# A change to a kernel

A Trainium2 kernel in raw Bass. Each change is traced through the code before it is run; then its result is given, and at the end why.

## The inputs

From the reference program:

~~~python
D_MODEL = 1024
BATCH = 1
SEQ = 256
DEPTH = 2
DEC_BATCH = 1
DEC_SEQ = 64
PAST_LEN = 256
CHUNK = 64
D_PLE = 256
N_ATT = (DEPTH + 1) // 2
N_REC = DEPTH // 2
HEAD_DIM = 64
FOX_HEADS = 8
Q_BLOCK = 128
SWA_HEADS = 8
SWA_KV_HEADS = 2
SWA_GROUP = SWA_HEADS // SWA_KV_HEADS
WINDOW = 128
WINDOW_CHUNKS = WINDOW // CHUNK
ML_HEADS = 4
ML_QK = 128
ML_V = 256
D_FF = 4096
CONV_W = 3
EPS = 1e-6
NEG = -1e30
ATT_SIZES = (FOX_HEADS * HEAD_DIM, FOX_HEADS * HEAD_DIM, FOX_HEADS * HEAD_DIM, FOX_HEADS, SWA_HEADS * HEAD_DIM, SWA_KV_HEADS * HEAD_DIM, SWA_KV_HEADS * HEAD_DIM)
REC_SIZES = (ML_HEADS * ML_QK, ML_HEADS * ML_QK, ML_HEADS * ML_V, ML_HEADS, ML_HEADS, ML_HEADS * ML_V)
ATT_IN = 3 * FOX_HEADS * HEAD_DIM + FOX_HEADS + SWA_HEADS * HEAD_DIM + 2 * SWA_KV_HEADS * HEAD_DIM
REC_IN = 2 * ML_HEADS * ML_QK + 2 * ML_HEADS * ML_V + 2 * ML_HEADS
ATT_OUT = (FOX_HEADS + SWA_HEADS) * HEAD_DIM
REC_OUT = ML_HEADS * ML_V
~~~

The reference program's inputs, by name, type and shape:

~~~text
x_prompt: float32 [1, 256, 1024]
x_sample: float32 [1, 64, 1024]
p_prompt: float32 [2, 1, 256, 256]
p_sample: float32 [2, 1, 64, 256]
cache_fox_k: float32 [1, 1, 256, 8, 64]
cache_fox_v: float32 [1, 1, 256, 8, 64]
cache_fox_logf: float32 [1, 1, 256, 8]
cache_swa_k: float32 [1, 1, 128, 2, 64]
cache_swa_v: float32 [1, 1, 128, 2, 64]
state_mlstm_c: float32 [1, 1, 4, 128, 256]
state_mlstm_n: float32 [1, 1, 4, 128]
state_mlstm_m: float32 [1, 1, 4]
state_ffn_conv: float32 [2, 1, 2, 4096]
ln_mix_pre: float32 [2, 1024]
ln_mix_post: float32 [2, 1024]
ln_ffn_pre: float32 [2, 1024]
ln_ffn_post: float32 [2, 1024]
w_att_in: float32 [1, 1024, 2312]
fox_fb: float32 [1, 8]
swa_sink: float32 [1, 8]
w_att_out: float32 [1, 1024, 1024]
w_rec_in: float32 [1, 1024, 3080]
rec_ig_b: float32 [1, 4]
rec_fg_b: float32 [1, 4]
rec_norm: float32 [1, 1024]
w_rec_out: float32 [1, 1024, 1024]
w_ffn_up: float32 [2, 1024, 8192]
ffn_conv_w: float32 [2, 3, 4096]
ffn_conv_b: float32 [2, 4096]
w_ffn_down: float32 [2, 4096, 1024]
w_ple: float32 [2, 256, 1024]
w_ple_gate: float32 [2, 1024, 1024]
~~~

## The kernel

This version passes the check below. Parts that the changes do not touch are left out, as marked.

~~~python
from contextlib import ExitStack
import concourse.bass as bass
from concourse import mybir
ACT = mybir.ActivationFunctionType
ALU = mybir.AluOpType
F32 = mybir.dt.float32
F32R = mybir.dt.float32r
X = mybir.AxisListType.X
P = 128
D = 1024
KT = D // P
TP, TS = 256, 64
T = TP + TS
# ... lines 14 to 17 left out
NH = 8
# ... lines 19 to 21 left out
R = 4
# ... lines 23 to 28 left out
REC_AT = {unit: i for i, unit in enumerate(REC_UNITS)}
UNITS, at = {}, 0
for l, n_in in ((0, len(ATT_COLS)), (1, len(REC_COLS))):
    for name, n in ((f"in{l}", n_in), (f"out{l}", 8), (f"ple_a{l}", 1), (f"up{l}", 2 * FT), (f"down{l}", FT), (f"ple_b{l}", 1), (f"gate{l}", 8)):
        UNITS[name] = at
        at += n
N_UNITS = at
AHEAD = 3
FIRST = 2
# ... lines 38 to 44 stand in the diff
    for s in range(2, 6):
        e += [("PT", s), ("S", s + 1)]
        e += [("u", 2 * s + 7), ("norm", s + 1)] if s < 5 else [("norm", s + 1), ("u", 2 * s + 7)]
# ... lines 48 to 52 left out
def recurrent_events():
    def units(*at):
        return [("unit", i) for i in at]
    e = units(0, 1) + [("stats",)] + units(2) + [("narrow",)] + units(3, 4, 5, 6) + [("rows",)] + units(7)
    e += [("spread", h) for h in range(MH)] + units(8) + [("W", 0), ("ktok", 0)] + units(9) + [("W", 1), ("ktok", 1)] + units(10) + [("vtok", 0)] + units(11)
    e += [("Y", 0)] + units(12) + [("scale", 0), ("vtok", 1), ("W", 2), ("ktok", 2)] + units(13) + [("Y", 1), ("Cs", 0)] + units(14)
    e += [("scale", 1), ("heads", 0)] + units(15) + [("W", 3), ("ktok", 3)] + units(16) + [("vtok", 2), ("Cs", 1)] + units(17) + [("Y", 2)] + units(18)
    e += [("scale", 2), ("heads", 1)] + units(19) + [("Cs", 2)] + units(20) + [("vtok", 3)] + units(21) + [("Y", 3)] + units(22) + [("scale", 3), ("heads", 2)]
# ... lines 61 to 67 stand in the diff
        elif name == "PT":
            o += [("pt_e", i), ("pt_o", i), ("pt_s", i)]
        elif name == "PV":
# ... lines 71 to 73 left out
        elif name in ("par", "cache", "vt", "pe", "lf"):
# ... lines 75 to 98 left out
    return o + [("y", 0), ("y", 1), ("y", 2), ("gate1", 7), ("y", 3), ("y", 4), ("y", 5), ("y_end", 0)]
GROUPS = {key: n for n, key in enumerate(group_order())}
assert len(GROUPS) == len(group_order())
# ... lines 102 to 107 stand in the diff
    for n, key in enumerate(group_order()):
        b = fixed.get(key)
        if b is None:
# ... lines 111 to 114 left out
        previous.append(last.get(b))
# ... lines 116 to 125 left out
def encoder_step(nc, I, O):
    ctx = ExitStack()
    with ctx:
        def sb(name, shape, dt=F32):
            return ctx.enter_context(nc.sbuf_tensor(name, shape, dt))
        made = {}
        def sem(name):
            if name not in made:
                made[name] = ctx.enter_context(nc.semaphore(name))
            return made[name]
# ... lines 136 to 154 left out
        petok = scratch("petok", [P, 2, 3, 256])
        prow = scratch("prow", [P, 2, P])
        nrow = scratch("nrow", [P, 2, P])
        pef = scratch("pef", [P, 4, T])
        wnr = scratch("wnr", [P, 2, KT, 8])
        kcache = scratch("kcache", [P, 2, 512])
# ... lines 161 to 164 left out
        PTs = scratch("PTs", [P, 384])
# ... lines 166 to 190 left out
        vcache = scratch("vcache", [P, 2, 512])
        kcs = scratch("kcs", [P, P])
        vcs = scratch("vcs", [P, P])
        clf = scratch("clf", [P, 2, NH])
        sinkb = scratch("sinkb", [P, NH])
# ... lines 196 to 216 left out
        xT = sb("xT", [P, KT, T])
        hH = sb("hH", [P, KT, T], F32R)
        hL = sb("hL", [P, KT, T], F32R)
# ... lines 220 to 222 left out
        wh = sb("wh", [P, R, D], F32R)
        wl = sb("wl", [P, R, D], F32R)
# ... lines 225 to 235 left out
        NC = sb("NC", [P, 2, P])
# ... lines 237 to 244 left out
        ident = sb("ident", [P, P])
        ones = sb("ones", [P, P])
# ... lines 247 to 250 left out
        bcol = sb("bcol", [8, 4])
        sgb = us
        bank = [ctx.enter_context(nc.psum_tensor(f"bank{i}", [P, 512], F32)) for i in range(8)]
        raw_landed = [sem(f"raw_landed{i}") for i in range(R)]
        hi_ready, lo_ready, unit_used = sem("hi_ready"), sem("lo_ready"), sem("unit_used")
        bank_done = [sem(f"bank_done{i}") for i in range(8)]
        def gid(name, i=0):
            return GROUPS[name, i]
        def gbank(g):
            return bank[BANKS[g]]
        def done(g):
            return bank_done[BANKS[g]]
        READ = {}
        def read_by(name, signal, n, earlier=0):
            for i in range(n):
                READ[gid(name, i)] = (signal, earlier + i + 1)
        for n, i in enumerate((1, 0, 2, 3)):
# ... lines 268 to 274 stand in the diff
                                ("vtok", "vtok_read", 8), ("Y", "Yn", 12), ("Cs", "C_new", MH), ("Cp", "Cp", MH), ("heads", "mo_f", 8)):
            read_by(name, signal, n)
        for i in range(6):
            READ[gid("y", i)] = ("ytok", i + 1)
        for l in range(2):
            for name, signal, n in (("cs", "csT", 1), ("gate", "sigm", 8), ("out", "mixed", 8), ("down", "ffn_mixed", 8)):
                read_by(f"{name}{l}", signal, n, l * n)
            for n, i in enumerate((0, 1, 4, 5, 6, 7)):
                READ[gid(f"ple{l}", i)] = ("ple_sb", 6 * l + n + 1)
# ... lines 284 to 299 left out
        for gi in range(len(GROUPS)):
# ... lines 301 to 303 left out
        def bank_free(eng, g):
            if PREVIOUS[g] is not None:
                name, value = READ[PREVIOUS[g]]
                eng.wait_ge(sem(name), value)
        def bank_full(eng, g, it=0):
            signal, value = FULL[g]
            eng.wait_ge(signal, value + it)
        def y_columns(half):
            return slice(0, 512) if half == 0 else slice(512, 896)
        def x_added(eng, stage, j):
            eng.wait_ge(sem("x_vector"), KT * (NORMS[stage] // 2) + j + 1)
        def add_squares(eng, ops, stage):
            base = ADDED[stage][0] - 1
            for n, j in enumerate(ADDED[stage]):
                eng.wait_ge(sem("sq"), 8 * NORMS[stage] + j + 1)
                if n:
                    eng.wait_ge(sem("sq_added"), added(stage, n))
                ops.tensor_tensor(sqb[:, base, :], sqb[:, base, :], sqb[:, j, :], ALU.add).then_inc(sem("sq_added"), 1)
# ... lines 322 to 326 left out
        def _(sp):
            sp.dma_start(xtok[:, 0, :], I["x_prompt"][0, 0:P]).then_inc(sem("ld_x"), 16)
            sp.dma_start(xtok[:, 1, :], I["x_prompt"][0, P:TP]).then_inc(sem("ld_x"), 16)
            sp.dma_start(xtok[0:TS, 2, :], I["x_sample"][0]).then_inc(sem("ld_x"), 16)
            def col_unit(w, c):
                return w[:, c:c + P].rearrange("(k p) c -> p k c", p=P)
            def load(u, src):
                if u >= R:
# ... lines 335 to 343 stand in the diff
                ple = [I["w_ple"][l][:, i * 512:(i + 1) * 512].rearrange("(k p) c -> p k c", p=P) for i in range(2)]
                load(UNITS[f"ple_a{l}"], ple[0])
                u0 = UNITS[f"up{l}"]
                with sp.Fori(0, FT // 2) as it:
                    for s in range(4):
                        u = u0 + s
                        sp.wait_ge(lo_ready, it * 4 + (u - R + 1))
                        c = it * (2 * P) + (s // 2) * P + (s % 2) * FF
                        src = I["w_ffn_up"][l][:, bass.ds(c, P)].rearrange("(k p) c -> p k c", p=P)
                        dst = raw[:, u % R, :].rearrange("p (k c) -> p k c", k=KT)
                        sp.dma_start(dst, src).then_inc(raw_landed[u % R], 16)
                u0 = UNITS[f"down{l}"]
                with sp.Fori(0, KT) as it:
                    for s in range(4):
                        u = u0 + s
                        sp.wait_ge(lo_ready, it * 4 + (u - R + 1))
                        src = I["w_ffn_down"][l][s * D:(s + 1) * D, bass.ds(it * P, P)].rearrange("(k p) c -> p k c", p=P)
                        dst = raw[:, u % R, :].rearrange("p (k c) -> p k c", k=KT)
                        sp.dma_start(dst, src).then_inc(raw_landed[u % R], 16)
# ... lines 363 to 365 left out
            for half in range(2):
                c = y_columns(half)
                for t in range(3):
                    sp.wait_ge(sem("ytok"), 3 * half + t + 1)
                    dst = O["y_prompt"][0, t * P:t * P + P] if t < 2 else O["y_sample"][0]
                    sp.dma_start(dst[:, c], xtok[0:TOK[t][1], t, c]).then_inc(sem("y_stored"), 16)
            sp.wait_ge(sem("y_end"), 1)
            sp.dma_start(O["y_prompt"][0, :, 896:D].rearrange("(t p) c -> p t c", p=P), xtok[:, 0:2, 896:D]).then_inc(sem("y_stored"), 16)
            sp.wait_ge(sem("y_end"), 2)
            sp.dma_start(O["y_sample"][0, :, 896:D], xtok[0:TS, 2, 896:D]).then_inc(sem("y_stored"), 16)
            sp.wait_ge(sem("y_stored"), 16 * 8)
        @block.gpsimd
        def _(pool):
# ... lines 379 to 391 left out
            g.memset(ones[:], 1.0).then_inc(sem("const"), 1)
# ... lines 393 to 404 left out
            link(g.memset(selR[:].bitcast(F32), 0.0))
            g.memset(gp[:], 0.0).then_inc(sem("const2"), 1)
# ... lines 407 to 441 stand in the diff
                pool.dma_start(dst, src, allow_slow_non_contiguous=short_rows).then_inc(st, 16)
                n_st[0] += 1
            for l in range(2):
                if l == 0:
                    def spread_queries(s):
                        pool.wait_ge(sem("in_read0"), 3 + s if s < 4 else 7 + 3 * (s - 4))
# ... lines 448 to 450 left out
                    pool.wait_ge(sem("in_read0"), 1)
# ... lines 452 to 456 left out
                    pool.wait_ge(ld_band, 16 * 3)
# ... lines 458 to 469 left out
                else:
                    signal, value = FULL[gid("down0", 7)]
                    pool.wait_ge(signal, value)
                    g.memset(wide[:].bitcast(F32), 0.0)
                    g.memset(selM[:].bitcast(F32), 0.0).then_inc(sem("M_zero"), 1)
                    pool.dma_start(C[:, :, 0:DV], I["state_mlstm_c"][0, 0].rearrange("h k v -> k h v")).then_inc(sem("ld_state"), 16)
                    pool.dma_start(C[:, :, DV:DV + 1], I["state_mlstm_n"][0, 0].rearrange("h (k a) -> k h a", a=1),
                                   allow_slow_non_contiguous=True).then_inc(sem("ld_state"), 16)
                    pool.dma_start(m0[:], I["state_mlstm_m"][0].to_broadcast([P, MH])).then_inc(sem("ld_state"), 16)
# ... lines 479 to 492 left out
                    g.tensor_copy(MT[TS:P, 384:448], MT[TS:P, TS:P]).then_inc(sem("M_init"), 1)
# ... lines 494 to 548 left out
        def _(pe):
            mmul = nc.tensor.matmul
            trans = nc.tensor.transpose
            def block3(u, k, out, rh, rl, first, last, end):
# ... lines 553 to 556 left out
                if end:
                    m.then_inc(unit_used, 1)
            def unit(u, out, rh, rl, first=True, last=True, hook=None, it=0, ks=range(8)):
                if 0 in ks:
                    pe.wait_ge(lo_ready, it + (u + 1))
# ... lines 562 to 565 left out
            def ahead(us, gs, rh, rl, hi_wait, lo_wait, summed=None):
                for k in range(8):
                    hi_wait(k)
                    if summed and 2 <= k < DIRECT + 2:
                        pe.wait_ge(sem("sq"), 8 * NORMS[summed] + k - 1)
                        tile_sums(k - 2, k == 2)
                    for u, gi in zip(us, gs):
                        if k == 0:
                            bank_free(pe, gi)
                            pe.wait_ge(lo_ready, u + 1)
                        for w in (wh, wl):
                            mmul(gbank(gi)[:, 0:T], w[:, u % R, k * P:(k + 1) * P], rh[:, k, :], start=w is wh and k == 0, stop=False)
                    lo_wait(k)
                    for u, gi in zip(us, gs):
                        m = mmul(gbank(gi)[:, 0:T], wh[:, u % R, k * P:(k + 1) * P], rl[:, k, :], start=False, stop=k == 7)
                        if k == 7:
                            m.then_inc(unit_used, 1)
            def prenorm_waits(stage):
                return [lambda k: pe.wait_ge(sem("h_hi"), eights(stage, k)), lambda k: pe.wait_ge(sem("h_lo"), eights(stage, k))]
# ... lines 585 to 589 left out
            def stats(stage):
                base = ADDED[stage][0] - 1
                pe.wait_ge(sem("sq_added"), added(stage, len(ADDED[stage])))
                tile_sums(base, base == 0)
                pe.wait_ge(sem("sq"), 8 * NORMS[stage] + KT)
                tile_sums(KT - 1, False, True)
# ... lines 596 to 600 left out
            def rms_at(stage, at):
                return lambda k: spread_rms(stage) if k == at else None
# ... lines 603 to 608 left out
            pe.wait_ge(sem("pads"), 2)
            def parameters(i):
                l, rows = i // 2, (prow, nrow)[i % 2]
                n = (P, 96 + 8 * l)[i % 2]
                gi = gid("par", i)
                bank_free(pe, gi)
# ... lines 615 to 631 stand in the diff
                if l:
                    pe.wait_ge(sem("wide"), 1)
                else:
# ... lines 635 to 637 left out
                for k in range(KT):
                    mmul(out, weights[:, k, :], hH[:, k, :], start=k == 0, stop=False)
                    m = mmul(out, weights[:, k, :], hL[:, k, :], start=False, stop=k == KT - 1)
                m.then_inc(done(gi), 1)
            def in_unit(l, i, hook=None, ks=range(8)):
                gi = gid(f"in{l}", i)
                if 0 in ks:
                    bank_free(pe, gi)
                unit(UNITS[f"in{l}"] + i, gbank(gi)[:, 0:T], hH, hL, hook=hook, ks=ks)
            def out_block(l, i, at):
                gi, u = gid(f"out{l}", i), UNITS[f"out{l}"] + i
                pe.wait_ge(sem(f"o_lo{l}"), at + 1)
                if at == 0:
                    bank_free(pe, gi)
                    pe.wait_ge(lo_ready, u + 1)
                block3(u, K_ORDER[at] if l == 0 else at, gbank(gi)[:, 0:T], OH, OL, at == 0, at == 7, at == 7)
            def out_blocks(l, at):
# ... lines 655 to 667 stand in the diff
                        if i == 2:
                            pe.wait_ge(sem("ld_par1"), 16 * 8)
                        parameters(i)
                    elif name == "pe":
                        if i == 0:
                            pe.wait_ge(sem("ld_pe"), 64)
                        gi = gid("pe", i)
                        bank_free(pe, gi)
# ... lines 676 to 696 left out
            def turn_cache(j):
                gi = gid("cache", j)
                bank_free(pe, gi)
                if j == 4:
                    pe.wait_ge(sem("ld_band"), 16 * 3)
                else:
                    pe.wait_ge(sem("ld_cache"), 16 * 3)
# ... lines 704 to 715 left out
            def turn_tok(name, i):
# ... lines 717 to 719 left out
                pe.wait_ge(sem("in_read0"), (2 if i == 0 else 9 + 3 * (i - 1)) if name == "vt" else (1 if i == 0 else 8 + 3 * (i - 1)))
# ... lines 721 to 723 left out
            def scores(s):
# ... lines 725 to 727 left out
                if fox:
                    pe.wait_ge(sem("in_read0"), 8 + 3 * p)
                    if p == 0:
                        pe.wait_ge(sem("cache_read"), 5)
                        pe.wait_ge(sem("F_rows"), 1)
                        pe.wait_ge(sem("sel"), 2)
# ... lines 734 to 739 stand in the diff
                k = kT[:, p, :] if fox else kdup[:, p // 2, :]
                kc = kcT[:, p, :] if fox else kcdup[:, p // 2, :]
                w = kc.shape[1]
                if fox:
                    for t in range(2):
                        for half in range(2):
                            hf, h = 64 * half, 2 * p + half
                            mmul(bank[4 + half][:, t * P:t * P + (t + 1) * P], selR[hf:hf + 40, h:h + 1].to_broadcast([40, P]),
# ... lines 748 to 759 left out
                mmul(bank[6][:, w:w + TS], QB[:, s, :], k[:, TP:T], start=False, stop=True, skip_group_check=True).then_inc(sem("s_done"), 1)
            def turn_weights(s):
# ... lines 762 to 775 left out
                trans(gbank(gi)[:, n * P:(n + 1) * P], S_sb[:, b, 768 + n * P - 64:768 + n * P + 64], ident[:]).then_inc(done(gi), 1)
            def values(s):
# ... lines 778 to 791 left out
                if s == 0:
                    pe.wait_ge(sem("PT_zero"), 1)
# ... lines 794 to 811 left out
            def input_recurrent():
                for e in recurrent_events():
                    name, a = e[0], e[1:]
                    if name == "unit":
                        if a[0] == 0:
                            ahead([UNITS["in1"], UNITS["in1"] + 1], [gid("in1", 0), gid("in1", 1)], hH, hL, *prenorm_waits("mixpre1"))
# ... lines 818 to 871 left out
                        pe.wait_ge(sem("P"), h + 1)
# ... lines 873 to 899 left out
            for l in range(2):
# ... lines 901 to 957 left out
                for i in range(8):
# ... lines 959 to 963 left out
                    if i == 0:
                        gi = gid(f"cs{l}", 0)
                        bank_free(pe, gi)
                        trans(gbank(gi)[:, 0:P], cs[:].rearrange("p a j -> p (a j)"), ident[:]).then_inc(done(gi), 1)
# ... lines 968 to 1000 left out
        def _(act):
            A = nc.scalar.activation
            for i, nm in enumerate(("ln_mix_pre", "ln_mix_post", "ln_ffn_pre", "ln_ffn_post")):
                act.dma_start(nrow[64 + 8 * i:72 + 8 * i, 0, :], I[nm][0].rearrange("(j c) -> j c", c=P)).then_inc(sem("ld_norms0"), 16)
            act.dma_start(nrow[0:64, 0, :], I["state_ffn_conv"][0, 0].rearrange("r (j c) -> (r j) c", c=P)).then_inc(sem("ld_norms0"), 16)
            def hi(u, it=None):
                if it is None:
                    if u >= N_UNITS:
                        return
                    act.wait_ge(raw_landed[u % R], 16 * (u // R + 1))
                    if u >= R:
                        act.wait_ge(unit_used, u - R + 1)
                else:
                    act.wait_ge(raw_landed[u % R], it * 16 + 16 * (u // R + 1))
                    act.wait_ge(unit_used, it * 4 + (u - R + 1))
                A(wh[:, u % R, :], raw[:, u % R, :], ACT.Copy).then_inc(hi_ready, 1)
            def prenorm(l, j, col):
                A(hH[:, j, :], xT[:, j, :], ACT.Copy, scale=NC[:, l, col + j:col + j + 1]).then_inc(sem("h_hi"), 1)
                A(sqb[:, j, :], xT[:, j, :], ACT.Square).then_inc(sem("sq"), 1)
            def tok_copy(name, i):
# ... lines 1021 to 1025 left out
                A(dst[:, t:3, c:c + P], b[:, t * P:3 * P].rearrange("p (t c) -> p t c", c=P), ACT.Copy).then_inc(sem(f"{name}_read"), 1)
# ... lines 1027 to 1035 left out
            def pt_copy(s):
# ... lines 1037 to 1040 left out
                A(PTe[:], gbank(gi)[:, 0:384], ACT.Copy).then_inc(sem("pt_e"), 1)
# ... lines 1042 to 1044 left out
                A(PTs[:, 0:n * P], gbank(gi)[:, 0:n * P], ACT.Copy)
                A(PTs[TS:P, n * P:(n + 1) * P], gbank(gi)[TS:P, n * P:(n + 1) * P], ACT.Copy).then_inc(sem("pt_s"), 1)
            def o_hi(s):
                gi = gid("o", s)
                bank_full(act, gi)
# ... lines 1050 to 1066 stand in the diff
                A(wnH[:], wnr[:, 1], ACT.Copy).then_inc(sem("narrow_hi"), 1)
                for r0 in range(0, P, 32):
                    ins = A(selR[r0:r0 + 8, :], ident[0:8, 0:8], ACT.Copy)
# ... lines 1070 to 1077 stand in the diff
                    elif name == "S":
                        weights(i)
                        if i == 0:
                            act.wait_ge(sem("pe_f"), 4)
                            A(peH[:].rearrange("p a t -> p (a t)"), pef[:].rearrange("p a t -> p (a t)"), ACT.Copy).then_inc(sem("pe_hi"), 1)
                    elif name == "PT":
                        pt_copy(i)
                        if i == 1:
                            act.wait_ge(sem("lf_abs"), 1)
                            A(lfz[1], lfz[1], ACT.Exp, scale=-1.0).then_inc(sem("lf_exp"), 1)
                            act.wait_ge(sem("lf_exp"), 1)
                            A(lfz[1], lfz[1], ACT.Ln, bias=cst[0:8, 1:2]).then_inc(sem("lf_ln"), 1)
                        elif i == 2:
                            act.wait_ge(sem("Frow"), 1)
                            A(FrowR[0:8, :], Frow, ACT.Copy)
                            A(FrowR[64:72, :], Frow, ACT.Copy).then_inc(sem("Frow_hi"), 1)
# ... lines 1094 to 1097 left out
                    elif name == "narrow":
                        gi = gid("narrow0", 0)
                        bank_full(act, gi)
                        A(lfz[1], gbank(gi)[32:40, 0:T], ACT.Copy).then_inc(sem("z_parts"), 1)
                    elif name == "o":
                        o_hi(i)
            def input_recurrent():
# ... lines 1105 to 1110 left out
                A(selM[32:36, :], ident[0:4, 0:4], ACT.Copy).then_inc(sem("sel_M"), 1)
                for e in recurrent_events():
                    name, a = e[0], e[1:]
                    if name == "unit":
                        i = a[0]
                        hi(u0 + i + R)
                        if i == 3:
                            act.wait_ge(sem("lf_abs"), 2)
                            A(zl, zl, ACT.Exp, scale=-1.0).then_inc(sem("lf_exp"), 1)
                            act.wait_ge(sem("lf_exp"), 2)
                            A(zl, zl, ACT.Ln, bias=cst[0:4, 1:2]).then_inc(sem("lf_ln"), 1)
                        elif i == 4:
                            act.wait_ge(sem("mu_ready"), 1)
                            A(NM[0:4, :], mu, ACT.Copy, scale=-1.0).then_inc(sem("mu_hi"), 1)
# ... lines 1125 to 1128 left out
                    elif name == "rows":
                        act.wait_ge(sem("rows_read"), 1)
                        A(tokG[:, 0:2, 32:36], tokG[:, 0:2, 32:36], ACT.Exp, scale=-1.0)
                        A(tokG[TS:P, 2, 32:36], tokG[TS:P, 2, 32:36], ACT.Exp, scale=-1.0).then_inc(sem("m_scales"), 1)
# ... lines 1133 to 1158 left out
                    elif name == "vtok":
# ... lines 1160 to 1162 left out
                        A(Vaug[:, h, 0:2, 0:DV], gbank(gi)[:, :].rearrange("p (t c) -> p t c", t=2), ACT.Copy).then_inc(sem("vtok_read"), 1)
                        gi = gid("vtok", 2 * h + 1)
                        bank_full(act, gi)
                        A(Vaug[TS:P, h, 2, 0:DV], gbank(gi)[TS:P, 0:DV], ACT.Copy).then_inc(sem("vtok_read"), 1)
# ... lines 1167 to 1174 left out
                            A(Y[rows, h % 2, t, :], gbank(gi)[rows, 0:DV], ACT.Square, accum_out=yf["ss"][rows, h % 2, t:t + 1]).then_inc(sem("Yss"), 1)
                    elif name == "heads":
                        for v in range(2):
# ... lines 1178 to 1184 stand in the diff
                else:
                    input_recurrent()
                for i in range(8):
# ... lines 1188 to 1190 left out
                    A(mix[:, i, :], gbank(gi)[:, 0:T], ACT.Copy, scale=NC[:, l, 72 + i:73 + i]).then_inc(sem("mixed"), 1)
                    hi(UNITS[f"out{l}"] + i + R)
                def prompt_state(h):
                    gi = gid("Cp", h)
                    bank_full(act, gi)
                    A(Cp[:, h, :], gbank(gi)[:, 0:DV + 1], ACT.Copy).then_inc(sem("Cp"), 1)
                def ple_copy(i):
                    gi = gid(f"ple{l}", i)
                    bank_full(act, gi)
                    A(ple_a[:, i, :] if i < 2 else sqb[:, i, :], gbank(gi)[:, 0:T], ACT.Copy).then_inc(sem("ple_sb"), 1)
# ... lines 1201 to 1223 left out
                def ffn_round(it, first=False):
# ... lines 1225 to 1228 left out
                    for s in range(2):
# ... lines 1230 to 1240 left out
                        A(FH[:, bass.ds(j, 1), :].rearrange("p a t -> p (a t)"), fb[:, s, :], ACT.Copy).then_inc(sem(f"f_hi{l}"), 1)
# ... lines 1242 to 1245 left out
                for i in range(8):
                    for q in range(4):
                        if q == 3:
# ... lines 1249 to 1251 left out
                            A(mix[:, i, :], gbank(gi)[:, 0:T], ACT.Copy, scale=NC[:, l, 88 + i:89 + i]).then_inc(sem("ffn_mixed"), 1)
                        hi(u0 + 4 * i + q + R)
                def x_hi(i):
                    x_added(act, f"ffnpost{l}", i)
                    A(OH[:, i, :], xT[:, i, :], ACT.Copy).then_inc(sem("xs_hi"), 1)
# ... lines 1257 to 1263 left out
                for i in range(8):
# ... lines 1265 to 1273 left out
                    if l == 1 and i >= 6:
                        c = y_columns(i - 6)
                        for t, (_, n) in enumerate(TOK):
                            gi = gid("y", 3 * (i - 6) + t)
                            bank_full(act, gi)
                            A(xtok[0:n, t, c], gbank(gi)[0:n, 0:c.stop - c.start], ACT.Copy).then_inc(sem("ytok"), 1)
# ... lines 1280 to 1283 left out
        def _(dve):
            V = nc.vector
            def lo(u, it=None):
                if it is None:
                    if u >= N_UNITS:
                        return
                    dve.wait_ge(hi_ready, u + 1)
                else:
                    dve.wait_ge(hi_ready, it * 4 + (u + 1))
                V.tensor_tensor(wl[:, u % R, :], raw[:, u % R, :], wh[:, u % R, :].bitcast(F32), ALU.subtract).then_inc(lo_ready, 1)
            def prenorm_lo(stage, l, j, col):
                dve.wait_ge(sem("h_hi"), eights(stage, j))
                V.scalar_tensor_tensor(out=hL[:, j, :], in0=xT[:, j, :], scalar=NC[:, l, col + j:col + j + 1],
                                       in1=hH[:, j, :].bitcast(F32), op0=ALU.mult, op1=ALU.subtract).then_inc(sem("h_lo"), 1)
            def mean_square(stage):
                dve.wait_ge(sem("sq_sum"), NORMS[stage] + 1)
                V.tensor_scalar(ms[:], bank[4][:, 0:3], 1.0 / D, EPS, ALU.mult, ALU.add).then_inc(sem("ms"), 1)
# ... lines 1301 to 1330 left out
            def narrow_rows(z):
# ... lines 1332 to 1338 left out
                dve.wait_ge(sem("ld_bias"), 64)
                V.tensor_scalar(z[0], z[0], bcol[:, 0:1], None, ALU.add).then_inc(s, 1)
# ... lines 1341 to 1343 left out
            def in0_read(i):
                bank_full(dve, gid("in0", i))
                p, kind = (i - 6) // 3, (i - 6) % 3
                if i == 0:
                    scaled(0, i, kplain[:])
                elif i == 1:
                    scaled(0, i, sqb[:, 4, :])
                elif i < 6:
                    scaled(0, i, mix[:, 2 + i, :], factor=HD ** -0.5)
                elif kind == 0:
                    scaled(0, i, mix[:, p, :], factor=HD ** -0.5)
                else:
                    scaled(0, i, (kT, sqb)[kind - 1][:, p, :])
# ... lines 1357 to 1394 left out
            V.memset(xtok[TS:P, 2, :], 0.0).then_inc(sem("pads"), 1)
            V.memset(petok[TS:P, :, 2, :], 0.0).then_inc(sem("pads"), 1)
            def input_attention():
                def par_in(i):
                    bank_full(dve, gid("par", i))
                    n = (P, 96 + 8 * (i // 2))[i % 2]
                    V.tensor_copy((PC, NC)[i % 2][:, i // 2, 0:n], gbank(gid("par", i))[:, 0:n]).then_inc(sem("par_in"), 1)
                def sink_rows(half):
                    src = sinkb[:].rearrange("p (a b) -> p a b", b=2)[:, :, half:half + 1]
                    rows = slice(64 * half, 64 * half + 64)
                    V.tensor_copy(sink5[:, :, 2 * half:2 * half + 1], src)
                    V.tensor_copy(sink5[:, :, 2 * half + 1:2 * half + 2], src)
                    V.tensor_copy(sink5[rows, :, 4:5], src[rows]).then_inc(sem("sinks"), 1)
                    if half:
                        dve.wait_ge(sem("sinks"), 2)
                        V.tensor_scalar(nsink5[:].rearrange("p a b -> p (a b)"), sink5[:].rearrange("p a b -> p (a b)"), -1.0, None, ALU.mult).then_inc(sem("sinks"), 1)
# ... lines 1411 to 1454 stand in the diff
                        gi = gid("pe", i)
                        bank_full(dve, gi)
                        V.tensor_copy(pef[:, i, :], gbank(gi)[:, 0:T]).then_inc(sem("pe_f"), 1)
                    elif name == "cache":
                        cache_in(i)
                    elif name == "narrow":
# ... lines 1461 to 1466 stand in the diff
                                            peH[:].rearrange("p a t -> p (a t)").bitcast(F32), ALU.subtract).then_inc(sem("pe_split"), 1)
                        elif i == 2:
# ... lines 1469 to 1494 left out
            def sum_forget():
# ... lines 1496 to 1507 left out
                total(TP + PAST, TS, lfz[0][:, TP:T], Frow[:, TP + PAST - 1:TP + PAST]).then_inc(sem("Frow"), 1)
            def gate_rows():
# ... lines 1510 to 1518 left out
                V.tensor_scalar(zf, zf, bcol[0:4, 2:3], None, ALU.add).then_inc(s, 1)
# ... lines 1520 to 1523 left out
            def running_rows():
# ... lines 1525 to 1535 left out
                V.scalar_tensor_tensor(out=G[0:4, :], in0=zi, scalar=bcol[0:4, 1:2], in1=Brow, op0=ALU.add, op1=ALU.subtract).then_inc(step, 1)
# ... lines 1537 to 1627 left out
                        V.tensor_tensor(Pm[TS:P, h % 2, 384:448], gbank(gi)[TS:P, 384:448], Dm[TS:P, h, 384:448], ALU.mult).then_inc(sem("P"), 1)
# ... lines 1629 to 1750 left out
~~~

## The check

Each version is built for the chip and then run in the instruction-level simulator with its race detector on. The run must end, and the outputs must be finite and agree with the reference within bounds. A version can fail by a data race, a semaphore race, a deadlock, NaN or inf, wrong values, a read of memory that it has not written, or a refusal by the build. The simulator fills memory that was never written with NaN and refuses most reads of bytes that still belong to an earlier tile.

## Change 1, to the kernel above

~~~diff
--- before.py
+++ after.py
@@ -38,7 +38,7 @@
 WARM = 16
 K_ORDER = [4, 5, 6, 7, 0, 1, 2, 3]
 def attention_events():
-    e = [("cache", 4), ("u", 4), ("pe", 0), ("pe", 1), ("par", 0), ("u", 5),
+    e = [("u", 4), ("u", 5), ("cache", 4), ("pe", 0), ("pe", 1), ("par", 0),
          ("S", 0), ("pe", 2), ("pe", 3), ("vt", 0), ("norm", 0), ("u", 6), ("PT", 0), ("cache", 0), ("cache", 1),
          ("S", 1), ("par", 2), ("par", 3), ("u", 7), ("norm", 1), ("PV", 0), ("narrow", 0), ("cache", 2), ("cache", 3), ("o", 0), ("u", 8),
          ("PT", 1), ("S", 2), ("u", 9), ("norm", 2), ("PV", 1), ("vt", 1), ("lf", 0), ("o", 1), ("u", 10)]
@@ -61,7 +61,7 @@
     e += units(23) + [("Cs", 3)]
     return e + [("out", 0), ("out", 1), ("heads", 3)] + [("out", k) for k in range(2, 6)]
 def group_order():
-    o = [("x", 0), ("x", 1), ("par", 1)] + [("x", j) for j in range(2, KT)] + [("in0", i) for i in range(4)]
+    o = [("par", 1)] + [("x", j) for j in range(KT)] + [("in0", i) for i in range(4)]
     for name, i in attention_events():
         if name == "u":
             o.append(("in0", i))
@@ -102,6 +102,8 @@
 def group_banks():
     fixed = {("pt_e", 7): 4, ("pt_o", 7): 5, ("pt_s", 7): 6}
     fixed.update({("o", s): 7 for s in range(8)})
+    fixed.update({("x", j): 4 + j % 4 for j in range(KT)})
+    fixed.update({("in0", 4): 6, ("in0", 5): 7})
     fixed.update({(f"ple{l}", i): 4 + i for l in range(2) for i in (2, 3)})
     upper = ("rows", "spread", "W", "Y", "Cs")
     banks, turn, last, previous = [], [0, 0], {}, []
@@ -268,7 +270,9 @@
             READ[gid("par", i)] = ("par_in", n + 1)
         for n, i in enumerate((4, 0, 1, 2, 3)):
             READ[gid("cache", i)] = ("cache_read", n + 1)
-        for name, signal, n in (("x", "x_in", 8), ("pe", "pe_f", 4), ("in0", "in_read0", 18),
+        for j in range(KT):
+            READ[gid("x", j)] = (("x_even", "x_odd")[j % 2], j // 2 + 1)
+        for name, signal, n in (("pe", "pe_f", 4), ("in0", "in_read0", 18),
                                 ("narrow0", "narrow_step0", 1), ("vt", "vt_read", 5), ("kt", "kt_read", 5), ("lf", "lf_read", 1),
                                 ("pt_e", "pt_e", 8), ("pt_o", "pt_o", 8), ("pt_s", "pt_s", 8), ("o", "o_lo0", 8), ("in1", "in_read1", 24),
                                 ("narrow1", "narrow_step1", 1), ("rows", "rows_read", 1), ("spread", "sdec", MH), ("W", "P", MH), ("ktok", "Kg", MH),
@@ -335,9 +339,42 @@
                     sp.wait_ge(lo_ready, u - R + 1)
                 dst = raw[:, u % R, :].rearrange("p (k c) -> p k c", k=src.shape[1])
                 sp.dma_start(dst, src).then_inc(raw_landed[u % R], 16)
+            par0, par, ld_pe, ld_cache, ld_band = sem("ld_par0"), sem("ld_par1"), sem("ld_pe"), sem("ld_cache"), sem("ld_band")
+            def first_loads():
+                sp.dma_start(kcs[:], I["cache_swa_k"][0, 0].rearrange("p h d -> p (h d)")).then_inc(ld_band, 16)
+                sp.dma_start(vcs[:], I["cache_swa_v"][0, 0].rearrange("p h d -> p (h d)")).then_inc(ld_band, 16)
+                sp.dma_start(sinkb[:], I["swa_sink"][0:1, :].to_broadcast([P, NH])).then_inc(ld_band, 16)
+                for i, nm in enumerate(("w_att_in", "w_rec_in")):
+                    c = (1536, 2048)[i]
+                    sp.dma_start(wnr[:, i], I[nm][0][:, c:c + 8].rearrange("(k p) c -> p k c", p=P)).then_inc(sem("ld_narrow"), 16)
+                sp.wait_ge(sem("pads"), 2)
+                for i in range(2):
+                    sp.dma_start(petok[:, i, 0:2, :], I["p_prompt"][i, 0].rearrange("(t p) d -> p t d", p=P)).then_inc(ld_pe, 16)
+                    sp.dma_start(petok[0:TS, i, 2, :], I["p_sample"][i, 0]).then_inc(ld_pe, 16)
+                sp.dma_start(prow[0:96, 0, :], I["ffn_conv_w"][0].rearrange("t (j c) -> (t j) c", c=P)).then_inc(par0, 16)
+                sp.dma_start(prow[96:128, 0, :], I["ffn_conv_b"][0].rearrange("(j c) -> j c", c=P)).then_inc(par0, 16)
+            def bias_loads():
+                sp.dma_start(kcache[:], I["cache_fox_k"][0, 0].rearrange("(t p) h d -> p t (h d)", p=P)).then_inc(ld_cache, 16)
+                sp.dma_start(bcol[:, 0:1], I["fox_fb"].rearrange("a h -> h a"), allow_slow_non_contiguous=True).then_inc(sem("ld_bias"), 16)
+                sp.dma_start(bcol[0:4, 1:2], I["rec_ig_b"].rearrange("a h -> h a"), allow_slow_non_contiguous=True).then_inc(sem("ld_bias"), 16)
+                sp.dma_start(bcol[0:4, 2:3], I["rec_fg_b"].rearrange("a h -> h a"), allow_slow_non_contiguous=True).then_inc(sem("ld_bias"), 16)
+                sp.dma_start(bcol[0:4, 3:4], I["state_mlstm_m"][0].rearrange("a h -> h a"), allow_slow_non_contiguous=True).then_inc(sem("ld_bias"), 16)
+            def value_loads():
+                sp.dma_start(vcache[:], I["cache_fox_v"][0, 0].rearrange("(t p) h d -> p t (h d)", p=P)).then_inc(ld_cache, 16)
+                sp.dma_start(clf[:], I["cache_fox_logf"][0, 0].rearrange("(t p) h -> p t h", p=P)).then_inc(ld_cache, 16)
+            def parameter_loads():
+                sp.dma_start(prow[0:96, 1, :], I["ffn_conv_w"][1].rearrange("t (j c) -> (t j) c", c=P)).then_inc(par, 16)
+                sp.dma_start(prow[96:128, 1, :], I["ffn_conv_b"][1].rearrange("(j c) -> j c", c=P)).then_inc(par, 16)
+                sp.dma_start(nrow[0:64, 1, :], I["state_ffn_conv"][1, 0].rearrange("r (j c) -> (r j) c", c=P)).then_inc(par, 16)
+                for i, nm in enumerate(("ln_mix_pre", "ln_mix_post", "ln_ffn_pre", "ln_ffn_post")):
+                    sp.dma_start(nrow[64 + 8 * i:72 + 8 * i, 1, :], I[nm][1].rearrange("(j c) -> j c", c=P)).then_inc(par, 16)
+                sp.dma_start(nrow[96:104, 1, :], I["rec_norm"][0].rearrange("(j c) -> j c", c=P)).then_inc(par, 16)
+            beside = {R: first_loads, 6: bias_loads, 7: value_loads, 8: parameter_loads}
             for l in range(2):
                 w_in, cols, w_out = (I["w_att_in"], ATT_COLS, I["w_att_out"]) if l == 0 else (I["w_rec_in"], REC_COLS, I["w_rec_out"])
                 for i, c in enumerate(cols):
+                    if l == 0 and i in beside:
+                        beside[i]()
                     load(UNITS[f"in{l}"] + i, col_unit(w_in[0], c))
                 for i in range(8):
                     load(UNITS[f"out{l}"] + i, col_unit(w_out[0], i * P))
@@ -407,35 +444,12 @@
             def inverse_rms(stage):
                 pool.wait_ge(sem("ms"), NORMS[stage] + 1)
                 g.tensor_tensor(rcol[:], ms[:], cst[:, 2:5], ALU.pow).then_inc(sem("rcol"), 1)
-            par0, par, ld_pe, ld_cache, ld_band = sem("ld_par0"), sem("ld_par1"), sem("ld_pe"), sem("ld_cache"), sem("ld_band")
-            pool.wait_ge(raw_landed[2], 16)
-            pool.dma_start(kcs[:], I["cache_swa_k"][0, 0].rearrange("p h d -> p (h d)")).then_inc(ld_band, 16)
-            pool.dma_start(vcs[:], I["cache_swa_v"][0, 0].rearrange("p h d -> p (h d)")).then_inc(ld_band, 16)
-            pool.dma_start(sinkb[:], I["swa_sink"][0:1, :].to_broadcast([P, NH])).then_inc(ld_band, 16)
-            for l in range(2):
-                pool.dma_start(petok[:, l, 0:2, :], I["p_prompt"][l, 0].rearrange("(t p) d -> p t d", p=P)).then_inc(ld_pe, 16)
-                pool.dma_start(petok[0:TS, l, 2, :], I["p_sample"][l, 0]).then_inc(ld_pe, 16)
-            for i, nm in enumerate(("w_att_in", "w_rec_in")):
-                c = (1536, 2048)[i]
-                pool.dma_start(wnr[:, i], I[nm][0][:, c:c + 8].rearrange("(k p) c -> p k c", p=P)).then_inc(sem("ld_narrow"), 16)
-            pool.dma_start(prow[0:96, 0, :], I["ffn_conv_w"][0].rearrange("t (j c) -> (t j) c", c=P)).then_inc(par0, 16)
-            pool.dma_start(prow[96:128, 0, :], I["ffn_conv_b"][0].rearrange("(j c) -> j c", c=P)).then_inc(par0, 16)
+            ld_band = sem("ld_band")
+            pool.wait_ge(sem("x_even"), KT // 2)
+            pool.wait_ge(sem("x_odd"), KT // 2)
+            g.memset(PTs[0:TS, P:3 * P], 0.0).then_inc(sem("PT_zero"), 1)
+            add_squares(pool, g, "mixpre0")
             inverse_rms("mixpre0")
-            pool.wait_ge(sem("x_in"), KT)
-            g.memset(PTs[0:TS, P:3 * P], 0.0).then_inc(sem("PT_zero"), 1)
-            pool.dma_start(kcache[:], I["cache_fox_k"][0, 0].rearrange("(t p) h d -> p t (h d)", p=P)).then_inc(ld_cache, 16)
-            pool.dma_start(bcol[:, 0:1], I["fox_fb"].rearrange("a h -> h a"), allow_slow_non_contiguous=True).then_inc(sem("ld_bias"), 16)
-            pool.dma_start(bcol[0:4, 1:2], I["rec_ig_b"].rearrange("a h -> h a"), allow_slow_non_contiguous=True).then_inc(sem("ld_bias"), 16)
-            pool.dma_start(bcol[0:4, 2:3], I["rec_fg_b"].rearrange("a h -> h a"), allow_slow_non_contiguous=True).then_inc(sem("ld_bias"), 16)
-            pool.dma_start(bcol[0:4, 3:4], I["state_mlstm_m"][0].rearrange("a h -> h a"), allow_slow_non_contiguous=True).then_inc(sem("ld_bias"), 16)
-            pool.dma_start(prow[0:96, 1, :], I["ffn_conv_w"][1].rearrange("t (j c) -> (t j) c", c=P)).then_inc(par, 16)
-            pool.dma_start(prow[96:128, 1, :], I["ffn_conv_b"][1].rearrange("(j c) -> j c", c=P)).then_inc(par, 16)
-            pool.dma_start(nrow[0:64, 1, :], I["state_ffn_conv"][1, 0].rearrange("r (j c) -> (r j) c", c=P)).then_inc(par, 16)
-            for i, nm in enumerate(("ln_mix_pre", "ln_mix_post", "ln_ffn_pre", "ln_ffn_post")):
-                pool.dma_start(nrow[64 + 8 * i:72 + 8 * i, 1, :], I[nm][1].rearrange("(j c) -> j c", c=P)).then_inc(par, 16)
-            pool.dma_start(nrow[96:104, 1, :], I["rec_norm"][0].rearrange("(j c) -> j c", c=P)).then_inc(par, 16)
-            pool.dma_start(vcache[:], I["cache_fox_v"][0, 0].rearrange("(t p) h d -> p t (h d)", p=P)).then_inc(ld_cache, 16)
-            pool.dma_start(clf[:], I["cache_fox_logf"][0, 0].rearrange("(t p) h -> p t h", p=P)).then_inc(ld_cache, 16)
             st = sem("stored")
             n_st = [0]
             def store(dst, src, short_rows=False):
@@ -615,17 +629,66 @@
                 trans(gbank(gi)[:, 0:n], rows[0:n, l, :], ident[0:n, 0:n]).then_inc(done(gi), 1)
             for i in range(WARM):
                 mmul(bank[7][:, 0:P], ones[:], ident[:], start=True, stop=True)
+            pe.wait_ge(sem("ld_norms0"), 16 * 5)
+            parameters(1)
             pe.wait_ge(sem("ld_x"), 48)
-            for j in range(KT):
+            def turn_x(j):
                 gi = gid("x", j)
                 bank_free(pe, gi)
                 turn_rows(gi, T, lambda t: xtok[:, t, :], j)
-                if j == 1:
-                    pe.wait_ge(sem("ld_norms0"), 16 * 5)
-                    parameters(1)
-                if j >= 3:
-                    for i in range(3):
-                        mmul(bank[7][:, 0:P], ones[:], ident[:], start=True, stop=True)
+            def first_units():
+                out = [gbank(gid("in0", i))[:, 0:T] for i in range(FIRST)]
+                def hi_hi(i, k):
+                    if k == 0:
+                        bank_free(pe, gid("in0", i))
+                        pe.wait_ge(hi_ready, i + 1)
+                    pe.wait_ge(sem("h_hi"), k + 1)
+                    mmul(out[i], wh[:, i, k * P:(k + 1) * P], hH[:, k, :], start=k == 0, stop=False)
+                def lo_hi(i, k):
+                    if k == 0:
+                        pe.wait_ge(lo_ready, i + 1)
+                    mmul(out[i], wl[:, i, k * P:(k + 1) * P], hH[:, k, :], start=False, stop=False)
+                def hi_lo(i, k):
+                    pe.wait_ge(sem("h_lo"), k + 1)
+                    m = mmul(out[i], wh[:, i, k * P:(k + 1) * P], hL[:, k, :], start=False, stop=k == 7)
+                    if k == 7:
+                        m.then_inc(unit_used, 1)
+                for j in range(4):
+                    turn_x(j)
+                for j in range(4, KT):
+                    hi_hi(0, j - 4)
+                    turn_x(j)
+                for k in range(4):
+                    lo_hi(0, k)
+                for k in range(4):
+                    hi_lo(0, k)
+                for k in range(4):
+                    hi_hi(1, k)
+                for k in (4, 5):
+                    hi_hi(0, k)
+                    lo_hi(0, k)
+                    hi_hi(1, k)
+                for k in range(6):
+                    lo_hi(1, k)
+                for k in range(4):
+                    hi_lo(1, k)
+                for k in (6, 7):
+                    for i in range(FIRST):
+                        hi_hi(i, k)
+                        lo_hi(i, k)
+                for k in range(4, 8):
+                    for i in range(FIRST):
+                        hi_lo(i, k)
+            def unit_hi_first(u, out):
+                a, b = wh[:, u % R, :], wl[:, u % R, :]
+                pe.wait_ge(hi_ready, u + 1)
+                for k in range(8):
+                    mmul(out, a[:, k * P:(k + 1) * P], hH[:, k, :], start=k == 0, stop=False)
+                pe.wait_ge(lo_ready, u + 1)
+                for k in range(8):
+                    mmul(out, a[:, k * P:(k + 1) * P], hL[:, k, :], start=False, stop=False)
+                    m = mmul(out, b[:, k * P:(k + 1) * P], hH[:, k, :], start=False, stop=k == 7)
+                m.then_inc(unit_used, 1)
             def narrow(l):
                 gi = gid(f"narrow{l}", 0)
                 bank_free(pe, gi)
@@ -655,13 +718,13 @@
                 for i in range(2):
                     out_block(l, i, at)
             def input_attention():
-                ahead([UNITS["in0"] + i for i in range(FIRST)], [gid("in0", i) for i in range(FIRST)], hH, hL,
-                      *prenorm_waits("mixpre0"))
-                in_unit(0, 2, lambda k: stats("mixpre0") if k == 5 else None)
-                in_unit(0, 3, rms_at("mixpre0", 6))
+                first_units()
+                bank_free(pe, gid("in0", 2))
+                unit_hi_first(UNITS["in0"] + 2, gbank(gid("in0", 2))[:, 0:T])
+                in_unit(0, 3)
                 for name, i in attention_events():
                     if name == "u":
-                        in_unit(0, i)
+                        in_unit(0, i, {4: lambda k: stats("mixpre0") if k == 2 else None, 5: rms_at("mixpre0", 2)}.get(i))
                     elif name == "par":
                         if i == 0:
                             pe.wait_ge(sem("ld_par0"), 16 * 2)
@@ -734,6 +797,7 @@
                 else:
                     pe.wait_ge(sem("in_read0"), 3 + p)
                     if p == 0:
+                        pe.wait_ge(sem("in_read0"), 6)
                         pe.wait_ge(sem("keys_doubled"), 4)
                         pe.wait_ge(sem("cache_read"), 1)
                 q = mix[:, p if fox else 4 + p, :]
@@ -1050,17 +1114,33 @@
                 A(OH[:, K_ORDER[s], :], gbank(gi)[:, 0:T], ACT.Copy).then_inc(sem("o_hi0"), 1)
             def input_attention():
                 for j in range(KT):
-                    act.wait_ge(sem("x_in"), j + 1)
                     if j == 0:
                         act.wait_ge(sem("par_in"), 1)
-                    A(hH[:, j, :], xT[:, j, :], ACT.Copy, scale=NC[:, 0, 64 + j:65 + j]).then_inc(sem("h_hi"), 1)
+                    gi = gid("x", j)
+                    if j % 2:
+                        bank_full(act, gi)
+                        x_tile = gbank(gi)[:, 0:T]
+                    else:
+                        act.wait_ge(sem("x_even"), j // 2 + 1)
+                        x_tile = xT[:, j, :]
+                    A(hH[:, j, :], x_tile, ACT.Copy, scale=NC[:, 0, 64 + j:65 + j]).then_inc(sem("h_hi"), 1)
+                    if j % 2:
+                        A(xT[:, j, :], gbank(gi)[:, 0:T], ACT.Copy).then_inc(sem("x_odd"), 1)
+                    if j == 0:
+                        hi(0)
                     if j == 3:
                         hi(1)
                 hi(2)
                 for j in range(KT):
+                    if j % 2:
+                        act.wait_ge(sem("x_odd"), j // 2 + 1)
+                    else:
+                        act.wait_ge(sem("x_even"), j // 2 + 1)
                     A(sqb[:, j, :], xT[:, j, :], ACT.Square).then_inc(sem("sq"), 1)
                     if j == 3:
                         hi(3)
+                hi(4)
+                hi(5)
                 act.wait_ge(sem("ld_narrow"), 32)
                 act.wait_ge(sem("const2"), 1)
                 A(wide0[:, :, 0:8], wnr[:, 0], ACT.Copy)
@@ -1070,8 +1150,8 @@
                 ins.then_inc(sem("sel"), 1)
                 act.wait_ge(sem("sel"), 1)
                 A(selS[:], selR[0:40, :].bitcast(F32).unsqueeze(2).to_broadcast([40, NH, 64]), ACT.Copy).then_inc(sem("sel"), 1)
-                for i in range(4):
-                    hi(i + R)
+                hi(6)
+                hi(7)
                 for name, i in attention_events():
                     if name == "u":
                         hi(i + R)
@@ -1178,7 +1258,6 @@
                             j = 2 * a[0] + v
                             act.wait_ge(sem("mo_f"), j + 1)
                             A(OH[:, j, :], obuf[:, v, :], ACT.Copy).then_inc(sem("o_hi1"), 1)
-            hi(0)
             for l in range(2):
                 if l == 0:
                     input_attention()
@@ -1411,44 +1490,46 @@
                 def x_in(j):
                     gi = gid("x", j)
                     bank_full(dve, gi)
-                    V.tensor_copy(xT[:, j, :], gbank(gi)[:, 0:T]).then_inc(sem("x_in"), 1)
+                    V.tensor_copy(xT[:, j, :], gbank(gi)[:, 0:T]).then_inc(sem("x_even"), 1)
+                def h_low(j):
+                    if j % 2:
+                        dve.wait_ge(sem("x_odd"), j // 2 + 1)
+                    else:
+                        dve.wait_ge(sem("x_even"), j // 2 + 1)
+                    prenorm_lo("mixpre0", 0, j, 64)
+                par_in(1)
                 x_in(0)
-                x_in(1)
-                par_in(1)
                 x_in(2)
-                x_in(3)
+                h_low(0)
                 lo(0)
                 x_in(4)
-                x_in(5)
+                h_low(1)
+                x_in(6)
+                h_low(2)
+                h_low(3)
                 lo(1)
-                x_in(6)
-                prenorm_lo("mixpre0", 0, 0, 64)
-                x_in(7)
-                for j in range(1, 8):
-                    prenorm_lo("mixpre0", 0, j, 64)
+                for j in range(4, 8):
+                    h_low(j)
                 lo(2)
                 lo(3)
-                add_squares(dve, V, "mixpre0")
+                dve.wait_ge(sem("ld_band"), 16 * 3)
+                sink_rows(0)
+                sink_rows(1)
+                lo(4)
+                mean_square("mixpre0")
+                lo(5)
                 dve.wait_ge(sem("narrow_hi"), 1)
                 V.tensor_tensor(wide0[:, :, 32:40], wnr[:, 0], wide0[:, :, 0:8].bitcast(F32), ALU.subtract)
                 V.tensor_tensor(wnL[:], wnr[:, 1], wnH[:].bitcast(F32), ALU.subtract).then_inc(sem("narrow_split"), 1)
-                dve.wait_ge(sem("ld_band"), 16 * 3)
-                sink_rows(0)
-                mean_square("mixpre0")
-                lo(4)
-                sink_rows(1)
-                lo(5)
+                lo(6)
                 rms_rows("mixpre0")
-                in0_read(0)
-                in0_read(1)
-                in0_read(2)
-                lo(6)
-                in0_read(3)
-                lo(7)
+                for i in range(4):
+                    in0_read(i)
                 for name, i in attention_events():
                     if name == "u":
                         in0_read(i)
-                        lo(i + R)
+                        if i > 5:
+                            lo(i + R)
                     elif name == "par":
                         par_in(i)
                     elif name == "pe":
@@ -1461,6 +1542,9 @@
                         narrow_rows(lfz)
                     elif name == "S":
                         scores_moved(i)
+                        if i == 0:
+                            for u in range(7, 10):
+                                lo(u)
                         if i == 1:
                             dve.wait_ge(sem("pe_hi"), 1)
                             V.tensor_tensor(peL[:].rearrange("p a t -> p (a t)"), pef[:].rearrange("p a t -> p (a t)"),
~~~

### Trace

1. The hunks in order.
- Events: `("u", 4), ("u", 5)` move ahead of `("cache", 4)`.
- Group order: `par 1` first, then `x 0..7`.
- Banks: `x j` fixed to 4 + j%4, `in0 4` to 6, `in0 5` to 7.
- READ: `x` is now read by `x_even` or `x_odd`, value j//2+1.
- SP: takes the loads that Pool issued, at units 4, 6, 7 and 8.
- Pool: loses those loads; gains two x waits and `add_squares`; the `PTs` memset moves up.
- PE: `first_units`, `unit_hi_first`; `stats` hooked into unit 4, the rms spread into unit 5; `scores(0)` gains `in_read0 >= 6`.
- ACT: evacuates odd x tiles; `hi(0..7)` rearranged.
- DVE: evacuates even x tiles; `lo` rearranged; `sink_rows` and `narrow_split` moved.

2. x banks. `x 0..3` take banks 4..7, and `x 4..7` the same again. `bank_free` for x 4 waits x_even 1, x 5 x_odd 1, x 6 x_even 2, x 7 x_odd 2. Even tiles are read from PSUM by DVE alone, since ACT takes `xT` after x_even. Odd tiles are read by ACT alone, twice, and `x_odd` rides on the second read. The Trainium skill states that the ScalarE queue is strict FIFO, so the first read precedes it. No bank has two reading engines at once. The WARM matmuls write bank 7 before x 3 on the same engine, and the skill has matmuls completing in program order. Closed.

3. Does the x phase deadlock?
- PE: x0..x3, then `hi_hi(0,0)` needs hi_ready 1 and h_hi 1. ACT j=0 waits par_in 1 and x_even 1, writes hH, then `hi(0)`. DVE has `par_in(1)` and `x_in(0)` first. PE issues `parameters(1)` before any x, so no cycle.
- Middle: x4 follows `hi_hi(0,0)`. DVE goes x0, x2, `h_low(0)`, `lo(0)` (hi_ready 1), x4. ACT j=1 gives h_hi 2 and x_odd 1, j=2 needs x_even 2, j=3 reads x3, then `hi(1)`.
- Last: x6 waits x_even 2; x7 waits x_odd 2. DVE `x_in(6)` follows `h_low(1)`, which needs only h_hi 2 and x_odd 1. ACT j=6 needs x_even 4, j=7 reads bank 7.
- `lo_hi(1)` needs lo_ready 2: `lo(1)` comes after `h_low(3)`, needing h_hi 4 and hi_ready 2. It closes.

4. Are all 24 products of units 0 and 1 formed? Unit 0: hi_hi 0..3, 4, 5, 6, 7; lo_hi 0..3, 4, 5, 6, 7; hi_lo 0..3, 4..7. Unit 1: hi_hi 0..3, 4, 5, 6, 7; lo_hi 0..5, 6, 7; hi_lo 0..3, 4..7. `start` falls on hi_hi k=0, `stop` on hi_lo k=7. The last pair increments `unit_used` for unit 0, then unit 1, in unit order. The two accumulate interleaved, so they need separate banks; the allocator is left out, but `ahead` also interleaved these two groups. Unit 2 reads `hL` without an h_lo wait of its own; the earlier `hi_lo(1, 7)` waited h_lo 8 on PE. It increments `unit_used` once after eight triples. Nothing is missing.

5. Weight ring. SP load 4 waits lo_ready 1, load 5 two, load 6 three, load 7 four, load 8 five, load 9 six. ACT `hi(4)` waits unit_used 1, `hi(5)` 2, `hi(6)` 3, `hi(7)` 4. DVE runs lo 0..3, then `lo(4)`, `mean_square`, `lo(5)`, narrow split, `lo(6)`.
Is there a cycle at `mean_square`? It waits sq_sum, which unit 4 gives at k=2; unit 4 waits lo_ready 5, and `lo(4)` precedes. The hook needs sq 8, written by ACT before `hi(4)`, and sq_added from Pool, whose waits are x_even 4, x_odd 4 and sq. Unit 5 waits lo_ready 6: `lo(5)` follows `mean_square` and needs only hi(5). `rms_rows` follows unit 5's spread, which needs `rcol` from Pool after `ms`. The narrow split waits ACT's `narrow_hi`, issued after `hi(5)`, and ld_narrow 32 from SP's first loads. It resolves.

6. Later lo order. In the events ACT issues `hi(8)` at u 4 (unit_used 5) and `hi(9)` at u 5 (unit_used 6), before `("S", 0)`. DVE performs `lo(7)`, `lo(8)`, `lo(9)` after `scores_moved(0)`. PE reaches S 0 before u 6; u 6 needs lo_ready 7, already given by `lo(6)`; u 7 needs 8, given after S 0. From u 6 on, `lo(i + R)` resumes with `lo(10)`: no unit is skipped or doubled. ACT's `pe_f` 4 wait in S 0 needs pe 2 and 3, which on PE and DVE follow S 0 and need no later ACT weight copy. No stall.

7. Banks 6 and 7 for `in0 4` and `in0 5`. Unit 4 waits x 6 read, x_even 4; unit 5 waits x_odd 4. S 0 writes banks 4 to 6: could it overwrite bank 6 before DVE reads it? `pe.wait_ge(sem("in_read0"), 6)` precedes the matmuls shown, and in_read0 counts 0,1,2,3,4,5 in DVE order. `o 0` in bank 7 has predecessor `in0 5`, READ value 6. Stats goes to bank 4, as `mean_square` reads `bank[4][:, 0:3]`; x 4 was read before, since ACT's Square of tile 4 waits x_even 3. The bank of `spread_rms` is in left-out lines; it would matter if it were 6 or 7.

8. Moved loads. ld_band 48 (3), ld_narrow 32 (2), ld_pe 64 (4), ld_par0 32 (2), ld_cache 48 (kcache, vcache, clf), ld_bias 64 (4), ld_par1 128 (3 + 4 + 1 = 8) all match their waits, and each wait asks the full total, so the skill's warning about partial DMA counts does not bite. All are plain fp32 copies, so HWDGE can take them. SP's `pads` 2 wait is met by DVE memsets that precede its first wait printed in `input_attention`.

9. Could a moved load strike scratch still in use? vcache and clf go after load 6, which waited lo_ready 3; `lo(2)` follows `h_low(7)`, which waited every x, so `xtok` has been read. kcache goes after lo_ready 2 only: at that point x 6 is in, while x 7's transposes may still read `xtok`. A race would need kcache to share bytes with xtok; the scratch addresses are left out. kcache is declared beside petok and wnr, which are loaded without any x wait in the old code too, and the later slot is reserved for vcache and clf. No printed line shows an overlap. `PTs` is cleared after x_even 4 and x_odd 4, the same event the old x_in 8 named.

10. Squares and names. `add_squares(pool, g, ...)` uses SBUF operands only and chains on sq_added. DVE overwrites `sqb[:, 4, :]` in `in0_read(1)` only after `rms_rows`, behind sq_sum. On Pool only `ld_band` stays bound; the printed Pool lines use no other dropped name.

11. Weighing. No cycle, miscount or unordered access is found in the printed lines. The riskiest access is S 0's write to bank 6 after `in0 4`, closed by `in_read0 >= 6`. What remains open is the unseen scratch placement of kcache and the bank of the rms spread. The forecast is a pass.

Verdict before the run: it passes the check (chance of passing: 77 in 100).

### Result

The version passed the check. It also gave the right result on a Trainium2 chip.

## Why change 1 passed

A near version failed with a data race:

~~~text
PsumBankConflict: PSUM bank conflict (core 0): Activation READ(bank4) and the earlier DVE READ(bank4) both use PSUM bank 4, partitions 0-31, and nothing orders them: the earlier instruction is DVE instruction #4 and engine Activation is only synchronized with DVE instructions through #3.
Prior Instruction I-7473 : DVE TensorCopy wait:S[bank_done4]>=1 out=[dt.float32@xT_set:[[2560, 128], [1, 320]]] in=[dt.float32@bank4_set:[[512, 128], [1, 320]]]  update:S[x_even]++1
[cut]
~~~

From that version to this one:

~~~diff
--- before.py
+++ after.py
@@ -636,6 +636,4 @@
                 gi = gid("x", j)
                 bank_free(pe, gi)
-                if j >= 4:
-                    pe.wait_ge(sem("h_hi"), j - 3)
                 turn_rows(gi, T, lambda t: xtok[:, t, :], j)
             def first_units():
@@ -1120,6 +1118,11 @@
                         act.wait_ge(sem("par_in"), 1)
                     gi = gid("x", j)
-                    bank_full(act, gi)
-                    A(hH[:, j, :], gbank(gi)[:, 0:T], ACT.Copy, scale=NC[:, 0, 64 + j:65 + j]).then_inc(sem("h_hi"), 1)
+                    if j % 2:
+                        bank_full(act, gi)
+                        x_tile = gbank(gi)[:, 0:T]
+                    else:
+                        act.wait_ge(sem("x_even"), j // 2 + 1)
+                        x_tile = xT[:, j, :]
+                    A(hH[:, j, :], x_tile, ACT.Copy, scale=NC[:, 0, 64 + j:65 + j]).then_inc(sem("h_hi"), 1)
                     if j % 2:
                         A(xT[:, j, :], gbank(gi)[:, 0:T], ACT.Copy).then_inc(sem("x_odd"), 1)
~~~

The likeliest break was bank 4 (and 6): DVE's `x_in` copies an even tile to `xT`, and ACT needs the same tile for `hH`. The rule, on the Trainium skill's PSUM page and in the message, is that two engines must not access one bank and quadrant at once, two reads included.

The near version read every tile straight from PSUM with `bank_full(act, gi)`, which waits for the matmul side only. The message names the DVE TensorCopy into `xT` from bank 4 waiting `S[bank_done4]>=1`, the copy of x 0. Its partner is likely ACT's `hH` copy for j = 0, whose only wait on DVE was `par_in` 1; the DVE instruction just before `x_in(0)` is `par_in(1)`, matching "through #3".

This version sends even tiles through `act.wait_ge(sem("x_even"), j // 2 + 1)` and `x_tile = xT[:, j, :]`, so ACT leaves banks 4 and 6 to DVE. Odd tiles are read by ACT alone, and DVE takes them from `xT` after `x_odd`. Each of banks 4 to 7 thus has one reader in the x phase, and the single signal in `READ[gid("x", j)]` suffices for PE's next write. By the skill the near version would risk `PSUM_COLLISION` on the chip; that is not run.

The trace in hindsight. Step 2 decided it: "Even tiles are read from PSUM by DVE alone", the property the near version lacked. Steps 4, 7 and 9 leaned on what is left out: the allocator's other placements, the bank of `spread_rms`, and the scratch addresses; "the later slot is reserved for vcache and clf" in step 9 is a guess. The pass shows no reported conflict from `kcache`, loaded after lo_ready 2 while x 7 may still be transposing, or from the rms spread. Step 11 ranked bank 6 at `scores(0)` as riskiest; the near version's run shows the even-tile reads were the closer danger.

To carry over. When a change splits PSUM evacuation between ScalarE and VectorE, list every reader of each bank: two reads need an order as much as a read and a write, and a wait on the matmul gives none between the readers.
